# A change to a kernel

A Trainium2 kernel in raw Bass. Each change is traced through the code before it is run; then its result is given, and at the end why.

## The inputs

From the reference program:

~~~python
D_MODEL = 1024
BATCH = 1
SEQ = 512
DEPTH = 1
SSM_HEADDIM = 64
SSM_HEADS = 16
SSM_INNER = SSM_HEADS * SSM_HEADDIM
SSM_GROUPS = 2
SSM_HPG = SSM_HEADS // SSM_GROUPS
SSM_STATE = 64
CONV_K = 4
CHUNK = 128
CONV_DIM = SSM_INNER + 2 * SSM_GROUPS * SSM_STATE
ATT_HEADS = 8
ATT_HEADDIM = 128
ATT_INNER = ATT_HEADS * ATT_HEADDIM
Q_BLOCK = 128
N_BRANCHES = 2
EPS = 1e-6
IN_SPLITS = (SSM_INNER, CONV_DIM, SSM_HEADS, ATT_INNER, ATT_INNER, ATT_INNER, ATT_INNER, ATT_HEADS, N_BRANCHES * D_MODEL)
IN_COLS = int(sum(IN_SPLITS))
DEPTH_2 = 2
N_A = DEPTH_2 // 2
N_B = DEPTH_2 - N_A
N_HEADS = 16
HEAD_DIM = D_MODEL // N_HEADS
CONV_W = 31
FFN_DIM = 2816
FFN_CONV_W = 3
PLE_DIM = 256
LN_EPS = 1e-5
DN_ALPHA = (2.0 * DEPTH_2) ** 0.25
DN_BETA = (8.0 * DEPTH_2) ** -0.25
_drawn_inputs = setup_inputs
def setup_inputs(seed=0):
    out = dict(first_inputs(seed))
    for name, value in second_inputs(seed + 1).items():
        if name != "x":
            out[name + "_2"] = value
    return out
def setup_inputs(seed=0):
    import zlib
    import numpy as np
    out = dict(_drawn_inputs(seed))
    spreads = {}
    factors = {'b_ada': 8.0,
     'norm_w': 4.372,
     'conv_b': 25.32,
     'd_skip': 200.0,
     'ssm_norm_w': 6.897,
     'b_gate': 29.973,
     'a_pw1_b_2': 8.0,
     'a_dw_b_2': 6.556,
     'a_ln_g_2': 75.281,
     'a_ln_b_2': 70.806,
     'a_pw2_b_2': 24.338,
     'ffn_conv_b_2': 8.0}
    for name, (base, spread) in spreads.items():
        noise = np.random.default_rng([zlib.crc32(name.encode()), seed]).standard_normal(out[name].shape)
        drawn = base * np.exp(spread * noise) if base else spread * noise
        out[name] = __import__('jax').numpy.asarray(drawn.astype(out[name].dtype))
    for name, factor in factors.items():
        out[name] = (out[name] * factor).astype(out[name].dtype)
    return out
~~~

## The kernel

This version passes the check below. Parts that the changes do not touch are left out, as marked.

~~~python
from contextlib import ExitStack
import numpy as np
import concourse.bass as bass
from concourse import mybir
F32 = mybir.dt.float32
F32R = mybir.dt.float32r
BF16 = mybir.dt.bfloat16
ACT = mybir.ActivationFunctionType
ALU = mybir.AluOpType
AX_X = mybir.AxisListType.X
P = 128
D = 1024
T = 512
KC = D // P
# ... lines 15 to 18 left out
CONV_K = 4
XBC = SSM_INNER + 2 * SSM_GROUPS * SSM_N
XBC_C = XBC // P
FOX_HEADS = 8
# ... lines 23 to 29 stand in the diff
PLE = 256
PC = PLE // P
LN_EPS, RMS_EPS = 1e-5, 1e-6
ALPHA = float((2.0 * 2) ** 0.25)
# ... lines 34 to 46 left out
V_GROUPS, V_S = 2, 2
V_BANKS = (4, 0)
STAGES = [("xbc", XBC_C // 2), ("q", 4), ("z", 4), ("k", 4), ("ssm_out", 8), ("v", 4), ("za", 4), ("att_out", 8),
          ("w_out", 4), ("pw1", 8), ("pw2", 4), ("gate0", 4), ("up0", FC), ("down0", 4 * DOWN_S),
          ("q1", 4), ("k1", 4), ("v1", 4), ("wo", 4), ("gate1", 4), ("up1", FC), ("down1", 4 * DOWN_S)]
SLOT0, GROUP0 = {}, {}
_g = _b = 0
for _name, _n in STAGES:
    SLOT0[_name], GROUP0[_name] = _g, _b
    _g += _n
    _b += _n // DOWN_S + 1 if _name.startswith("down") else V_GROUPS if _name in ("v", "v1") else _n
NSLOTS = _g
COUNT = dict(STAGES)
# ... lines 60 to 66 stand in the diff
    _c += _n
NPAR = _c
class Step:
    def __init__(self, first, turn=0):
        self.first, self.turn = first, turn
    def val(self, mul=1, add=0):
        return mul * self.first + add + 2 * mul * self.turn
    def half(self, mul=1, add=0):
        return (mul * self.first + add) // 2 + mul * self.turn
    def odd(self, mul=1, add=0):
        return (mul * self.first + add) % 2
class Chain:
    def __init__(self, eng, sem):
        self.eng, self.sem, self.base, self.k = eng, sem, 0, 0
# ... lines 81 to 104 left out
def build(nc, w, w_ada, w_gate, c_row, w_small, w_ple, p_t, x_t, par, out):
    with ExitStack() as ctx:
        KB = 1024
        base = (nc.sbuf_base + 31) // 32 * 32
        def at(name, kb, shape, dt=F32):
            return nc.alloc_sbuf_tensor_at(name, shape, dt, offset=base + int(kb * KB))
        def sem(name):
            return ctx.enter_context(nc.semaphore(name))
# ... lines 113 to 115 left out
        RAW = at("RAW", 48, [P, 2, 16, P])
        WH = at("WH", 64, [P, 2, 16, P], F32R)
        WL = at("WL", 80, [P, 2, 16, P], F32R)
        A = 96
# ... lines 120 to 167 left out
        AW = [at(f"AW{i}", o, [P, SBC]) for i, o in enumerate((192, A + 32, A + 42, A + 37, A + 2))]
        AW_OF = [4 if h == 2 else h % 4 for h in range(SB_HEADS)]
        EXH = [at(f"EXH{i}", 26 + 5 * i, [P, SBC], F32R) for i in range(2)]
# ... lines 171 to 183 stand in the diff
        PWR = at("PWR", A + 36, [P, PC, D])
        WPH = at("WPH", A + 44, [P, PC, D], F32R)
        WPL = at("WPL", A + 52, [P, PC, D], F32R)
# ... lines 187 to 192 left out
        def small(name, shape, dt=F32):
            nonlocal o
            t = at(name, o, shape, dt)
            n = int(np.prod(shape[1:])) * (2 if dt == BF16 else 4)
            o += (n + 31) // 32 * 32 / KB
            return t
        IDENT = small("IDENT", [P, P])
        TRI = small("TRI", [P, P])
        IDB = small("IDB", [P, P], BF16)
        M_FOX = small("M_FOX", [P, P], BF16)
        M_SB = small("M_SB", [P, P], BF16)
        M_SSM = small("M_SSM", [P, P], BF16)
        ADAV = small("ADAV", [P, 3 * KC])
        GX = small("GX", [P, KC])
        GXB = small("GXB", [P, KC])
        COLS = small("COLS", [P, 8])
        MEANC, ONEC, NEGC, EPS_LN, EPS_RMS, SGN, PAIRC, CHUNKC = (COLS[:, i:i + 1] for i in range(8))
        STAT = small("STAT", [P, 3, NT * FOX_HEADS])
        DDT = small("DDT", [P, NT, SSM_HEADS])
        EL = small("EL", [P, HPG, NT])
        AEXP = small("AEXP", [P, SSM_HEADS])
# ... lines 214 to 219 stand in the diff
        SWL = at("SWL", A + 86.5, [P, KC, SMALL], F32R)
        PS = ctx.enter_context(nc.psum_tensor("PS", [P, 8, T], F32))
        NB = PS[:, 4, :]
# ... lines 223 to 226 left out
        def col(name, i=0, n=1):
            return PAR[:, PCOL[name] + i:PCOL[name] + i + n]
        def dcol(name, i):
            if isinstance(i, int):
                return col(name, i)
            return PAR[:, bass.ds(i + PCOL[name], 1)]
# ... lines 233 to 239 left out
        raw_in = [sem("raw_in0"), sem("raw_in1")]
        w_hi, w_lo = sem("w_hi"), sem("w_lo")
        slot_done = sem("slot_done")
        tok_done = sem("tok_done")
        bank_free = sem("bank_free")
# ... lines 245 to 260 left out
        zs_ready, yz_ready = sem("zs_ready"), sem("yz_ready")
        sig_ready = sem("sig_ready")
        lg_ready, nm_ready, p_exp, pn_ready, tr_ready, pt_ready, pv_done, ot_ready = (sem(s) for s in (
# ... lines 264 to 271 stand in the diff
            "ple_in", "ple_hi", "ple_lo", "pg_ready", "pg_used"))
        gc_ready, sl_ready, ff_hi, ff_lo = (sem(s) for s in ("gc_ready", "sl_ready", "ff_hi", "ff_lo"))
        tri_ready = sem("tri_ready")
# ... lines 275 to 297 left out
        def cols(h):
            return slice(h * HT, (h + 1) * HT)
        def pair(t, p, cc=slice(0, T)):
# ... lines 301 to 306 left out
        for s in ("ssm_out", "att_out", "pw1", "gate0", "gate1"):
            SIG0[s] = _n
            _n += COUNT[s]
# ... lines 310 to 317 stand in the diff
        SB_PARTS = (slice(T, SBC), slice(0, T))
        block = ctx.enter_context(nc.Block())
        @block.gpsimd
        def _(pool):
            own = Chain(pool, pool_own)
            own.did(nc.gpsimd.memset(IDENT[:], 0.0))
# ... lines 324 to 346 left out
            def ln_lo(stage, lo, src, hi):
                i = LN_AFTER[stage]
                for h in range(2):
                    for p in range(NP):
                        pool.wait_ge(lhi_ready, 2 * NP * i + NP * h + p + 1)
                        nc.gpsimd.tensor_tensor(pair(lo, p, cols(h)), pair(src, p, cols(h)),
                                                pair(hi, p, cols(h)).bitcast(F32), ALU.subtract).then_inc(ln_ready, 1)
            def weight_lo(g):
                pool.wait_ge(w_hi, g + 1)
                pool.wait_ge(w_lo, g)
                nc.gpsimd.tensor_tensor(WL[:, g % 2], RAW[:, g % 2], WH[:, g % 2].bitcast(F32),
                                        ALU.subtract).then_inc(w_lo, 1)
            def chunk_sum(c):
                pool.wait_ge(cv_ready, c + 1)
                if c < 2:
                    pool.wait_ge(cm_copy, 1)
                    nc.gpsimd.tensor_tensor(CV[:, c, :], CV[:, c, :], M0S[:], ALU.subtract).then_inc(cv_moved, 1)
# ... lines 364 to 368 left out
                else:
                    pool.wait_ge(cv_sum, c - 1)
                    first = ACCV[:, :, 0, :]
                nc.gpsimd.tensor_tensor(ACCV[:, :, 0, :], first, halves(CV[:, c, :]), ALU.add).then_inc(cv_sum, 1)
# ... lines 373 to 382 left out
            def first_lo(m):
                pool.wait_ge(hi_ready, m + 1)
                nc.gpsimd.tensor_tensor(L[:, m, :], XN[:, m, :], H[:, m, :].bitcast(F32), ALU.subtract).then_inc(h_ready, 1)
# ... lines 386 to 392 left out
            weight_lo(2)
            pool.wait_ge(gate_in, 16)
            pool.wait_ge(crow_copy, 1)
            for m in range(KC):
# ... lines 397 to 414 stand in the diff
            for h, p in ((0, 2), (0, 3), (1, 3)):
                x = pair(X, p, cols(h))
                pool.wait_ge(mr_ready, h + 1)
                pool.wait_ge(st_acc, 2 * LN_AFTER["down1"] + 2)
                own.did(nc.gpsimd.tensor_tensor(x, x, MR[:, h, 0, :].unsqueeze(1).to_broadcast([P, 2, HT]), ALU.subtract))
# ... lines 420 to 423 left out
        def _(sp):
            sp.dma_start(PAR[:], par).then_inc(par_in, 16)
            for p in (0, 2):
                sp.dma_start(pair(X, p), pair(x_t, p)).then_inc(x_in[p], 16)
            sp.dma_start(RAW[:, 0], w[0]).then_inc(raw_in[0], 16)
            for m in range(1, KC, 2):
                sp.dma_start(ADA[m][:], w_ada[m]).then_inc(ada_in[m], 16)
            sp.dma_start(SWR[:], w_small).then_inc(sw_in, 16)
            for g in (2, 3):
                sp.wait_ge(w_lo, g - 1)
# ... lines 434 to 447 stand in the diff
            sp.wait_ge(out_done, 16 * KC)
        @block.tensor
        def _(pe):
            own = None
            def product(ps, wh, wl, xh, xl, start, stop, skip=False):
                nc.tensor.matmul(ps, wh, xh, start=start, stop=False, skip_group_check=skip)
                nc.tensor.matmul(ps, wh, xl, start=False, stop=False, skip_group_check=skip)
                return nc.tensor.matmul(ps, wl, xh, start=False, stop=stop, skip_group_check=skip)
            def slot(s, stage, units, ready=None, last=True, mul=1, part=0, ks=KC, midway=None):
                g0 = SLOT0[stage] + part
                p = s.odd(mul, g0)
                b = s.odd(1, GROUP0[stage])
                pe.wait_ge(w_lo, s.val(mul, g0 + 1))
                if part == 0 and not (isinstance(s.val(), int) and s.val(1, GROUP0[stage]) < 2):
                    pe.wait_ge(bank_free, s.val(1, GROUP0[stage] - 1))
# ... lines 463 to 477 left out
            def slot_step(i, stage, units):
                j, k = divmod(i, KC)
                p, b = (SLOT0[stage] + j) % 2, (GROUP0[stage] + j) % 2
                if k == 0:
                    pe.wait_ge(w_lo, SLOT0[stage] + j + 1)
                    pe.wait_ge(bank_free, GROUP0[stage] + j - (0 if stage == "za" and j == 0 else 1))
# ... lines 484 to 492 left out
            def token_major(stage):
                kp = KC // V_S
                for j in range(COUNT[stage]):
                    g, part = divmod(j, V_S)
                    p = (SLOT0[stage] + j) % 2
                    pe.wait_ge(w_lo, SLOT0[stage] + j + 1)
                    if g == 1 and part == 0:
                        pe.wait_ge(bank_free, GROUP0[stage])
# ... lines 501 to 530 left out
            def last_slot(stage, units, ready=None):
# ... lines 532 to 534 left out
                part = per - 1
                ks = min(KC, FC - part * KC) if per > 1 else KC
                group = GROUP0[stage] + COUNT[stage] // per - (per == 1)
                pe.wait_ge(w_lo, g + 1)
                pe.wait_ge(bank_free, group - 1)
# ... lines 540 to 549 left out
            def first_slot(stage, after, units, stats_midway):
                g, b = SLOT0[stage], GROUP0[stage] % 2
                pe.wait_ge(w_lo, g + 1)
                pe.wait_ge(bank_free, GROUP0[stage] - 1)
# ... lines 554 to 581 left out
            for k in range(KC):
                pe.wait_ge(h_ready, k + 1)
                for j in range(2):
                    if k == 0:
                        pe.wait_ge(w_lo, j + 1)
# ... lines 587 to 602 left out
            def running_sums():
# ... lines 604 to 611 left out
                nc.tensor.matmul(total, ones, DA[:, :, 0:SSM_HEADS], start=False, stop=True,
                                 skip_group_check=True).then_inc(cs_ps, 1)
# ... lines 614 to 704 left out
            def y(i):
# ... lines 706 to 712 left out
                for c in range(NT):
# ... lines 714 to 718 left out
                    for u in range(2 if c else 0):
                        mm = nc.tensor.matmul(PS[u * 64:u * 64 + 64, 4 + i % 2, cc],
                                              ST[g * 64:g * 64 + 64, c - 1, (r + u) * 64:(r + u) * 64 + 64],
                                              CE[g * 64:g * 64 + 64, r + u, cc], start=False, stop=True,
                                              skip_group_check=True)
# ... lines 724 to 739 left out
            def logits(i):
                h, qb = divmod(i, NT)
                n = (qb + 1) * P
                if i < 2:
                    pe.wait_ge(bank_free, GROUP0["v"] + 1)
# ... lines 745 to 748 left out
                nc.tensor.matmul(ps[:, 0:n], QK[:, h, qb * P:n], QK[:, KC + h, 0:n], start=False, stop=False,
                                 skip_group_check=True)
                nc.tensor.matmul(ps[:, 0:n], SEL[:, 32 + h:33 + h].to_broadcast([P, P]), CSX[:, 0:n], start=False,
                                 stop=True, skip_group_check=True).then_inc(lg_ready, 1)
# ... lines 753 to 760 left out
            def values(h):
# ... lines 762 to 764 left out
                for kc in range(NT):
                    mm = nc.tensor.matmul(PS[:, 7, kc * P:T], VTOK_F[:, kc, h * P:(h + 1) * P], PT[:, kc, kc * P:T],
                                          start=kc == 0, stop=True, skip_group_check=True)
# ... lines 768 to 775 left out
                if 2 <= i < n + 2:
                    turn(i - 2)
            gemm("att_out", ((YH, YLA), hl), (ya_lo, lambda k: k + 1))
# ... lines 779 to 794 stand in the diff
                slot(Step(m), "pw1", (hl, hl))
                if m == 2:
                    pe.wait_ge(cv_ready, 1)
                    nc.tensor.matmul(M0, CHUNKC.to_broadcast([P, P]), CV[:, 0, :], start=True,
                                     stop=True).then_inc(cm_ps, 1)
                taps(m - 1)
            taps(KC - 1)
            ln_stats("conv", 0)
            ln_stats("conv", 1)
            mixed("pw2", (ylh, ylh), after="conv")
            def feed_forward(layer, mix):
                gate = f"gate{layer}"
                def ple(j):
                    if j == 1:
                        pe.wait_ge(bank_free, GROUP0[gate])
# ... lines 810 to 830 left out
                for j in range(COUNT[down] // DOWN_S):
                    for part in range(DOWN_S):
                        pe.wait_ge(ff_lo, FC * layer + min(KC * (part + 1), FC))
# ... lines 834 to 845 left out
            def zs(h):
                pb, c = (h % 2) * 64, h // 2
                r = slice(pb, pb + 64)
                if h == 0:
                    pe.wait_ge(bank_free, GROUP0["v1"] + V_GROUPS)
# ... lines 851 to 861 left out
                for kc in order:
                    mm = nc.tensor.matmul(reg[kc][:, 0:P], IDB[:], M_SB[:], start=False, stop=True,
                                          skip_group_check=True)
# ... lines 865 to 908 left out
        def _(act):
# ... lines 910 to 912 left out
            def split_hi(s, mul, g):
                if isinstance(s.val(), int) and s.val(mul, g) >= NSLOTS:
                    return
                p = s.odd(mul, g)
                act.wait_ge(raw_in[p], 16 * s.half(mul, g) + 16)
                if not (isinstance(s.val(), int) and s.val(mul, g) < 2):
                    act.wait_ge(slot_done, s.val(mul, g - 1))
                a(WH[:, p], RAW[:, p], ACT.Copy).then_inc(w_hi, 1)
            def slots(stage, body, per=0, tail=0, head=0, split_first=True):
                g0 = SLOT0[stage]
# ... lines 923 to 927 left out
            def evacuated(s, stage):
                act.wait_ge(slot_done, s.val(1, SLOT0[stage] + 1))
# ... lines 930 to 939 left out
            def norm_hi(n, dst, hi, bias=None, func=ACT.Identity, ms=range(KC)):
                for m in ms:
                    act.wait_ge(t_ready, KC * n + m + 1)
                    if bias is None:
                        a(hi[:, m, :], dst[:, m, :], ACT.Copy).then_inc(hi_ready, 1)
# ... lines 945 to 970 left out
            for m in range(KC):
# ... lines 972 to 977 left out
                a(XN[:, m, :], XN[:, m, :], ACT.Identity, bias=ADAV[:, m:m + 1],
                  scale=GX[:, m:m + 1]).then_inc(hi_ready, 1)
# ... lines 980 to 1024 left out
            def copy(stage, dst, m0, scale):
                def body(s, p):
                    evacuated(s, stage)
                    act.wait_ge(bank_free, s.val(1, GROUP0[stage]))
                    a(rows(dst, s.val(2, m0), 2), PS[:, 2 * p:2 * p + 2, :], ACT.Copy,
                      scale=scale).then_inc(bank_free, 1)
# ... lines 1031 to 1042 left out
            def z(s, p):
                evacuated(s, "z")
                act.wait_ge(bank_free, s.val(1, GROUP0["z"]))
                a(rows(ZS, s.val(2), 2), PS[:, 2 * p:2 * p + 2, :], ACT.Silu).then_inc(bank_free, 1)
# ... lines 1047 to 1056 left out
            def v_copy(stage, vtok, group):
                def body(s, p):
                    g, part = divmod(s.first, V_S)
                    if part < V_S - 1:
                        return
                    if g == 0:
                        act.wait_ge(bank_free, GROUP0[stage])
# ... lines 1064 to 1069 left out
                    ins.then_inc(bank_free, 1)
# ... lines 1071 to 1082 left out
            def p_turned(i):
# ... lines 1084 to 1087 left out
                a(PT[:, 0:qb + 1, qb * P:(qb + 1) * P],
                  PS[:, 6, 0:(qb + 1) * P].rearrange("p (k q) -> p k q", q=P), ACT.Copy).then_inc(pt_ready, 1)
            n = NT * FOX_HEADS
            def za(j):
                act.wait_ge(slot_done, SLOT0["za"] + j + 1)
                act.wait_ge(bank_free, GROUP0["za"] + j)
                b = (GROUP0["za"] + j) % 2
                a(ZA[:, 2 * j:2 * j + 2, :], PS[:, 2 * b:2 * b + 2, :], ACT.Silu).then_inc(bank_free, 1)
            def gated_hi(m):
                act.wait_ge(ya_ready, m + 1)
                a(YH[:, m, :], QK[:, m, :], ACT.Copy).then_inc(ya_hi, 1)
            def half_hi(g, half):
                u = slice(KC * half, KC * half + KC)
                if half == 0:
                    act.wait_ge(raw_in[g % 2], 16 * (g // 2) + 16)
# ... lines 1103 to 1106 left out
            for i in range(n + 2):
# ... lines 1108 to 1112 left out
                if i < n:
                    w_ = (i % NT + 1) * P
# ... lines 1115 to 1128 left out
            def att_out(s, p):
                gates("att_out", KC, "b_gate")(s, p)
                act.wait_ge(mg_ready, s.val(1, 1))
                a(rows(MH, s.val(), 1), rows(P1, s.val(), 1), ACT.Copy).then_inc(mg_hi, 1)
            slots("att_out", att_out)
            def ln_squares(stage, p):
# ... lines 1135 to 1137 left out
                else:
                    act.wait_ge(bank_free, GROUP0[stage] + p + 1)
# ... lines 1140 to 1148 left out
            def rms_std(stage, h):
# ... lines 1150 to 1152 left out
                a(PS[:, 4 + h, HT:T], VAR[:, h], ACT.Exp, scale=-0.5).then_inc(lstd_ready, 1)
            def rms_hi(stage, h, p):
                act.wait_ge(lt_ready, 2 * NP * LN_AFTER[stage] + NP * h + p + 1)
                a(pair(H, p, cols(h)), pair(X, p, cols(h)), ACT.Copy).then_inc(lhi_ready, 1)
            g0 = SLOT0["w_out"]
# ... lines 1158 to 1173 left out
            split_hi(Step(0), 1, SLOT0["pw1"] + 1)
# ... lines 1175 to 1177 left out
                act.dma_start(PWR[:], w_ple[layer]).then_inc(ple_in, 16)
                act.dma_start(PR[:], p_t[layer]).then_inc(ple_in, 16)
            def split_ple_hi(layer):
                act.wait_ge(ple_in, 32 * (layer + 1))
# ... lines 1182 to 1212 stand in the diff
                        act.wait_ge(cv_moved, c + 1)
                    else:
# ... lines 1215 to 1223 stand in the diff
            chunk_square(KC - 2)
            act.wait_ge(cp_ps, KC)
            load_ple(0)
            act.wait_ge(cv_sq_sum, KC - 4)
            for h in range(2):
                act.wait_ge(cv_ready, KC + h)
                chunk_square(KC - 1, cols(h))
            def ln_std(stage, h):
                act.wait_ge(lst_ps, 2 * LN_AFTER[stage] + h + 1)
                if stage == "down1":
                    own.did(a(MR[:, h, 0, :], PS[:, 4 + h, 0:HT], ACT.Copy))
# ... lines 1235 to 1242 left out
                a(PS[:, 4 + h, HT:T], VAR[:, h], ACT.Exp, scale=-0.5).then_inc(lstd_ready, 1)
                if stage == "down1":
                    a(MR[:, h, 1, :], VAR[:, h], ACT.Exp, scale=-0.5).then_inc(mr_ready, 1)
            def ln_out(stage, h, p, g, b):
# ... lines 1247 to 1250 left out
                a(pair(H, p, cols(h)), pair(X, p, cols(h)), ACT.Copy).then_inc(lhi_ready, 1)
            def conv_out(h, p):
# ... lines 1253 to 1256 left out
                a(pair(YH, p, cols(h)), pair(CV, p, cols(h)), ACT.Copy).then_inc(lhi_ready, 1)
# ... lines 1258 to 1264 left out
            def mixed(stage, ahead=lambda: None):
                g0 = SLOT0[stage]
# ... lines 1267 to 1279 left out
            def feed_forward(layer, mix):
                def ple(j):
                    act.wait_ge(pg_ready, KC // 2 * layer + j + 1)
                    b = ple_bank(layer, j)
                    a(PO[:, 2 * j:2 * j + 2, :], PS[:, b:b + 2, :], ACT.Copy).then_inc(pg_used, 1)
# ... lines 1285 to 1301 left out
                def gate_body(s, p):
                    evacuated(s, gate)
                    act.wait_ge(bank_free, s.val(1, GROUP0[gate]))
# ... lines 1305 to 1308 left out
                def up_body(s, p):
                    act.wait_ge(gc_ready, s.val(1, FC * layer + 1))
                    a(TT[:, p, :], TT[:, 3, :], ACT.Silu).then_inc(sl_ready, 1)
                    act.wait_ge(bank_free, s.val(1, GROUP0[up] + 1))
                    a(rows(FH, s.val(), 1), TT[:, 3:4, :], ACT.Copy).then_inc(ff_hi, 1)
# ... lines 1314 to 1316 left out
                g0 = SLOT0[down]
# ... lines 1318 to 1354 left out
            act.wait_ge(w_hi, SLOT0["q1"] + 2)
            slots("q1", q1_hi, head=COUNT["q1"], split_first=False)
            slots("k1", k1_hi, head=COUNT["k1"])
            act.wait_ge(bank_free, GROUP0["v1"])
# ... lines 1359 to 1366 left out
            def sb_out_hi(h):
                pb = (h % 2) * 64
                act.wait_ge(sb_pv, h // 2 + 1)
                a(SYH[pb:pb + 64, h // 2, :], PS[pb:pb + 64, 4 * (h % 2) + 3, :], ACT.Copy).then_inc(so_hi, 1)
# ... lines 1371 to 1389 left out
            def finished(h, p):
# ... lines 1391 to 1394 left out
                for m in (2 * p, 2 * p + 1):
                    a(X[:, m, cols(h)], X[:, m, cols(h)], ACT.Identity, bias=col("out_b", KC + m),
                      scale=col("out_g", KC + m)).then_inc(out_ready, 1)
# ... lines 1398 to 1408 left out
        def _(dve):
# ... lines 1410 to 1417 left out
            def slots(stage, body, per=0, tail=0, head=0, split_first=True):
                g0 = SLOT0[stage]
# ... lines 1420 to 1484 left out
            def xbc(s):
                p = s.odd(1, GROUP0["xbc"])
                evacuated(s, "xbc")
                for tap in range(CONV_K):
                    d = tap
                    for u in range(2):
                        m = s.val(2, u)
                        w_ = dcol("conv_w", s.val(2, u + (CONV_K - 1 - tap) * XBC_C))
# ... lines 1493 to 1613 left out
            for j in range(COUNT["k"]):
                split_lo(Step(j), 1, SLOT0["k"] + 1)
                if j == 0:
                    for m in range(KC):
                        dve.wait_ge(bank_free, GROUP0["z"] + m // 2 + 1)
# ... lines 1619 to 1631 left out
            def gated(m):
                dve.wait_ge(bank_free, GROUP0["za"] + m // 2 + 1)
                v.tensor_tensor(QK[:, m, :], QK[:, m, :], ZA[:, m, :], ALU.mult).then_inc(ya_ready, 1)
            def gated_lo(m):
                dve.wait_ge(ya_hi, m + 1)
                v.tensor_tensor(YLA[:, m, :], QK[:, m, :], YH[:, m, :].bitcast(F32), ALU.subtract).then_inc(ya_lo, 1)
# ... lines 1638 to 1640 left out
            def half_lo(g, half):
# ... lines 1642 to 1645 left out
                if half:
                    ins.then_inc(w_lo, 1)
            for i in range(n + 1):
                if i % KC in (3, 4) and i < n:
                    half_lo(SLOT0["za"] + i // KC + 1, i % KC - 3)
                if i < n:
                    w_ = (i % NT + 1) * P
# ... lines 1653 to 1656 left out
                if i:
                    j = i - 1
                    h, qb = divmod(j, NT)
                    w_ = (qb + 1) * P
# ... lines 1661 to 1682 left out
            def att_out(s, p):
# ... lines 1684 to 1687 left out
                dve.wait_ge(bank_free, s.val(1, GROUP0["att_out"] + 1))
# ... lines 1689 to 1691 left out
                v.tensor_tensor(rows(ML, s.val(), 1), p1, rows(MH, s.val(), 1).bitcast(F32),
                                ALU.subtract).then_inc(mg_lo, 1)
# ... lines 1694 to 1719 left out
            def w_out(j):
                bank = 2 * ((GROUP0["w_out"] + j) % 2)
                dve.wait_ge(slot_done, SLOT0["w_out"] + j + 1)
# ... lines 1723 to 1726 left out
                ins.then_inc(bank_free, 1)
            def w_out_half(h):
                if h == 0:
                    dve.wait_ge(half_done, SQ_OF["w_out"] + 1)
                else:
                    dve.wait_ge(slot_done, SLOT0["w_out"] + COUNT["w_out"])
# ... lines 1733 to 1737 left out
            def rms_scale(h, p):
                own.settle()
                ins = None
                for m in (2 * p, 2 * p + 1):
                    if ins and (h, p) == (0, 1):
                        ins.then_inc(bank_free, 1)
# ... lines 1744 to 1755 left out
            split_lo(Step(0), 1, SLOT0["w_out"] + 4)
# ... lines 1757 to 1764 left out
            rms_scale(0, 2)
            rms_scale(0, 3)
            ln_rstd("w_out", 1)
# ... lines 1768 to 1776 stand in the diff
                final = isinstance(s.val(), int) and s.val() == KC - 1
                dve.wait_ge(sig_ready, s.val(1, SIG0["pw1"] + 1))
                free(s, "pw1", v.scalar_tensor_tensor(rows(HC, s.val(), 1)[:, :, PAD:PAD + T],
                                                      PS[:, 2 * p:2 * p + 1, :], dcol("pw1_b", s.val()),
                                                      TT[:, p:p + 1, :], ALU.add, ALU.mult))
# ... lines 1782 to 1791 stand in the diff
                        if isinstance(s.val(), int) and s.val() == 2:
                            dve.wait_ge(cm_copy, 1)
                        ins = v.scalar_tensor_tensor(dst, src, w_, PS[:, 7:8, :], ALU.mult, ALU.subtract)
# ... lines 1795 to 1798 left out
                    elif n < 2:
                        own.did(v.tensor_scalar(dst, src, w_, None, ALU.mult))
                    else:
# ... lines 1802 to 1804 left out
                        own.did(v.scalar_tensor_tensor(cv if n == taps - 2 else dst, src, w_, dst, ALU.mult, ALU.add))
                    if n == 6 and not (isinstance(s.val(), int) and s.val() == 0):
                        dve.wait_ge(cp_ps, s.val())
                        before = rows(CV, s.val(1, -1), 1)
                        v.tensor_tensor(before, before, PS[:, 6:7, :], ALU.add).then_inc(cv_ready, 1)
                own.settle()
                own.did(v.scalar_tensor_tensor(cv, cv, dcol("dw_b", s.val()), dsts[(taps - 1) % 2], ALU.add, ALU.add))
            def ln_var(stage, h):
                dve.wait_ge(shift_sq, 2 * SHIFT_OF[stage] + h + 1)
                v.tensor_tensor(VAR[:, h], PS[:, 4 + h, HT:T], VAR[:, h], ALU.subtract).then_inc(var_ready, 1)
# ... lines 1815 to 1834 left out
            dve.wait_ge(cp_ps, KC)
            for h in range(2):
                v.tensor_tensor(last[:, cols(h)], last[:, cols(h)], PS[:, 7, cols(h)], ALU.add).then_inc(cv_ready, 1)
            for h in range(2):
                dve.wait_ge(cv_ready, KC + h)
                dve.wait_ge(cv_sum, KC - 2)
# ... lines 1841 to 1861 left out
                own.did(v.tensor_scalar(X[:, m, :], X[:, m, :], ALPHA, col("pw2_b", m), ALU.mult, ALU.add))
            def split_ple_lo(layer):
                dve.wait_ge(ple_hi, layer + 1)
                own.did(v.tensor_tensor(WPL[:], PWR[:], WPH[:].bitcast(F32), ALU.subtract))
                v.tensor_tensor(PPL[:], PR[:], PPH[:].bitcast(F32), ALU.subtract).then_inc(ple_lo, 1)
            split_ple_lo(0)
            def ln_front(stage, first=1.0, ahead=lambda: None):
                per, g0, b0 = per_group(stage), SLOT0[stage], GROUP0[stage]
# ... lines 1870 to 1874 left out
                def group(j):
# ... lines 1876 to 1881 left out
                    ins.then_inc(bank_free, 1)
                    dve.wait_ge(bank_free, b0 + j + 1)
                own.settle()
                if stage == "pw2":
                    dve.wait_ge(w_lo, g0 + 2)
                else:
                    splits(0, per)
                dve.wait_ge(slot_done, g0 + per)
# ... lines 1890 to 1893 left out
                v.tensor_tensor(pair(X, 0), pair(X, 0), shift, ALU.subtract).then_inc(d_ready, 1)
# ... lines 1895 to 1901 left out
                dve.wait_ge(slot_done, g0 + 2 * per)
# ... lines 1903 to 1909 left out
                dve.wait_ge(slot_done, g0 + 3 * per)
# ... lines 1911 to 1916 left out
                if per > 1:
                    splits(3 * per + 1, 4 * per - 1)
                    dve.wait_ge(slot_done, g0 + 4 * per - 1)
                    group(3)
                    splits(4 * per - 1, 4 * per)
            def ln_half(stage, h):
# ... lines 1923 to 1925 left out
                else:
                    dve.wait_ge(slot_done, SLOT0[stage] + COUNT[stage])
# ... lines 1928 to 1930 left out
            def ln_half_chunks(stage, h):
# ... lines 1932 to 1934 left out
                if h:
                    ins.then_inc(bank_free, 1)
                    dve.wait_ge(bank_free, GROUP0[stage] + COUNT[stage] // per + (per > 1))
# ... lines 1938 to 1985 left out
            def feed_forward(layer, mix):
# ... lines 1987 to 1997 left out
                def up_body(s, p):
# ... lines 1999 to 2003 left out
                    for d in range(FCONV_K):
                        w_ = dcol("fconv_w", s.val(1, (layer * FCONV_K + FCONV_K - 1 - d) * FC))
# ... lines 2006 to 2020 left out
                    v.tensor_tensor(rows(FL, s.val(), 1), c, rows(FH, s.val(), 1).bitcast(F32),
                                    ALU.subtract).then_inc(ff_lo, 1)
# ... lines 2023 to 2027 left out
            dve.wait_ge(raw_in[g % 2], 16 * (g // 2) + 16)
            dve.wait_ge(slot_done, g - 1)
            v.tensor_copy(WH[:, g % 2], RAW[:, g % 2]).then_inc(w_hi, 1)
# ... lines 2031 to 2052 left out
            for i in range(SB_HEADS + 2):
                if i < SB_HEADS:
# ... lines 2055 to 2064 left out
                    for n, cc in enumerate(SB_PARTS):
                        dve.wait_ge(sp_hi, 2 * i + n + 1)
                        v.tensor_tensor(EXL[i % 2][:, cc], ex[:, cc], EXH[i % 2][:, cc].bitcast(F32),
                                        ALU.subtract).then_inc(sp_lo, 1)
                for h in (i - 4, i - 3) if i >= 4 and i % 2 == 0 else (i - 3, i - 2) if i == SB_HEADS + 1 else ():
                    pb = (h % 2) * 64
                    dve.wait_ge(so_hi, h + 1)
                    v.tensor_tensor(SYL[pb:pb + 64, h // 2, :], PS[pb:pb + 64, 4 * (h % 2) + 3, :],
                                    SYH[pb:pb + 64, h // 2, :].bitcast(F32), ALU.subtract).then_inc(so_lo, 1)
# ... lines 2074 to 2081 left out
def _slots(i):
# ... lines 2083 to 2092 left out
    pw1 = i["a_pw1_w_2"][0]
# ... lines 2094 to 2100 left out
    out = [np.stack(s, axis=1) for part in parts for s in part]
    return np.stack(out).reshape(NSLOTS, P, 2 * KC * P)
def _params(i):
    col = lambda a: np.asarray(a).reshape(-1, P).T
    rows = {
        "norm_w": i["norm_w"], "b_ada": i["b_ada"], "conv_w": i["conv_w"], "conv_b": i["conv_b"],
        "d_skip": np.repeat(i["d_skip"], SSM_P), "ssm_norm_w": i["ssm_norm_w"], "b_gate": i["b_gate"],
        "final_norm_w": i["final_norm_w"], "pw1_b": i["a_pw1_b_2"], "dw_w": i["a_dw_w_2"], "dw_b": i["a_dw_b_2"],
        "ln_g": i["a_ln_g_2"], "ln_b": i["a_ln_b_2"], "pw2_b": i["a_pw2_b_2"], "mix_g": i["ln_mix_g_2"],
        "mix_b": i["ln_mix_b_2"], "fconv_w": i["ffn_conv_w_2"], "fconv_b": i["ffn_conv_b_2"],
        "out_g": i["ln_ffn_g_2"], "out_b": i["ln_ffn_b_2"],
    }
    par = np.zeros((P, NPAR), np.float32)
# ... lines 2114 to 2119 stand in the diff
    return par
def kernel(**inputs):
    import concourse.bacc as bacc
    from concourse.bass_utils import run_bass_kernel_spmd
    i = {k: np.asarray(a) for k, a in inputs.items()}
    chunks = lambda a: a.reshape(-1, P, a.shape[-1]).transpose(1, 0, 2)
    rows_of = lambda part: i["w_ada"][:, part * D:(part + 1) * D].T.reshape(KC, P, D)
    w_small = np.zeros((D, SMALL), np.float32)
    w_small[:, 0:SSM_HEADS] = i["w_in"][:, DT0:DT0 + SSM_HEADS]
    w_small[:, 32:SMALL] = i["w_in"][:, FL0:FL0 + FOX_HEADS]
    arrays = {
        "w": _slots(i),
        "w_ada": np.stack([rows_of(1), rows_of(0)], axis=2),
# ... lines 2133 to 2147 left out
~~~

## The check

Each version is built for the chip and then run in the instruction-level simulator with its race detector on. The run must end, and the outputs must be finite and agree with the reference within bounds. A version can fail by a data race, a semaphore race, a deadlock, NaN or inf, wrong values, a read of memory that it has not written, or a refusal by the build. The simulator fills memory that was never written with NaN and refuses most reads of bytes that still belong to an earlier tile.

## Change 1, to the kernel above

~~~diff
--- before.py
+++ after.py
@@ -23,7 +23,9 @@
 SB_HEADS, SB_DIM = 16, 64
 DW_K = 31
 PAD = DW_K - 1
-PE_TAPS, PE_LAST = 9, 13
+TAPS, QUADS = 4, 4
+PE_TAPS = TAPS * QUADS
+HSW = T + TAPS * (QUADS - 1)
 FFN = 2816
 FC = FFN // P
 FCONV_K = 3
@@ -60,7 +62,7 @@
 PCOL, _c = {}, 0
 for _name, _n in [("norm_w", KC), ("b_ada", 3 * KC), ("conv_w", CONV_K * XBC_C), ("conv_b", XBC_C),
                   ("d_skip", KC), ("ssm_norm_w", KC), ("b_gate", 2 * KC), ("final_norm_w", KC), ("pw1_b", 2 * KC),
-                  ("dw_w", DW_K * KC), ("dw_b", KC), ("ln_g", KC), ("ln_b", KC), ("pw2_b", KC), ("mix_g", 2 * KC),
+                  ("dw_w", DW_K * KC), ("dw_s", KC * QUADS * 4), ("dw_b", KC), ("ln_g", KC), ("ln_b", KC), ("pw2_b", KC), ("mix_g", 2 * KC),
                   ("mix_b", 2 * KC), ("fconv_w", 2 * FCONV_K * FC), ("fconv_b", 2 * FC), ("out_g", 2 * KC),
                   ("out_b", 2 * KC), ("small_b", 1), ("a_log", SSM_HEADS)]:
     PCOL[_name] = _c
@@ -171,13 +173,11 @@
         EXL = [at(f"EXL{i}", 36 + 5 * i, [P, SBC], F32R) for i in range(2)]
         HC = at("HC", A + 0, [P, KC, PAD + T])
         CV = at("CV", A + 20, [P, KC, T])
-        DG = at("DG", A + 36, [P, 2, 2, PE_LAST, P], F32R)
-        M0S = at("M0S", A + 62, [P, T])
+        DG = at("DG", A + 36, [P, 2, QUADS, P])
+        HS = at("HS", A + 44, [P, 2, 4, HSW])
+        M0S = at("M0S", 192, [P, T])
         ACCV = at("ACCV", A + 84, [P, 2, 2, HT])
         SQV = at("SQV", A + 88, [P, 2, T])
-        DW = at("DW", A + 64, [P, 2, PE_LAST * KC], F32R)
-        HCH = at("HCH", A + 68, [P, 2, PAD + T], F32R)
-        HCL = at("HCL", A + 73, [P, 2, PAD + T], F32R)
         FH = at("FH", A + 0, [P, FC, T], F32R)
         FL = at("FL", A + 44, [P, FC, T], F32R)
         PPL = at("PPL", A + 88, [P, PC, T], F32R)
@@ -214,6 +214,7 @@
         CSX = small("CSX", [P, T], F32R)
         SEL = small("SEL", [P, 64], F32R)
         TRIR = small("TRIR", [P, P + 1], F32R)
+        I32 = small("I32", [P, 32])
         assert base + o * KB <= nc.sbuf_usable_end, (o, (nc.sbuf_usable_end - base) / KB)
         SWR = at("SWR", A + 84, [P, KC, SMALL])
         SWH = at("SWH", A + 85.25, [P, KC, SMALL], F32R)
@@ -264,8 +265,8 @@
             "lg_ready", "nm_ready", "p_exp", "pn_ready", "tr_ready", "pt_ready", "pv_done", "ot_ready"))
         za_ready, ya_ready, ya_hi, ya_lo = (sem(s) for s in ("za_ready", "ya_ready", "ya_hi", "ya_lo"))
         mg_ready, mg_hi, mg_lo = sem("mg_ready"), sem("mg_hi"), sem("mg_lo")
-        hc_hi, hc_lo, dw_hi, dw_lo, dg_ready, cp_ps, cv_ready, cv_sum = (sem(s) for s in (
-            "hc_hi", "hc_lo", "dw_hi", "dw_lo", "dg_ready", "cp_ps", "cv_ready", "cv_sum"))
+        hs_in, i32_ready, dg_ready, cp_ps, cv_ready, cv_sum = (sem(s) for s in (
+            "hs_in", "i32_ready", "dg_ready", "cp_ps", "cv_ready", "cv_sum"))
         sele_ready = sem("sele_ready")
         cst_ready, csp_ps, csx_hi, csx_lo = sem("cst_ready"), sem("csp_ps"), sem("csx_hi"), sem("csx_lo")
         ple_in, ple_hi, ple_lo, pg_ready, pg_used = (sem(s) for s in (
@@ -310,8 +311,6 @@
         K_PART = [range(0), range(0, 4), range(4, 8), range(0)]
         GATE_LAG = 3
         FIRST_LO = True
-        def pe_taps(s):
-            return PE_LAST if isinstance(s.val(), int) and s.val() == KC - 1 else PE_TAPS
         def ple_bank(layer, j):
             return 2 * ((GROUP0[f"gate{layer}"] + 1) % 2) if j % 2 else 6
         SB_OFF = {0: 0, 1: T, 3: T + 3 * P, 2: 2 * T}
@@ -397,18 +396,13 @@
                 nc.gpsimd.tensor_tensor(GA[:, m, :], GA[:, m, :], CROWS[:], ALU.mult).then_inc(gate_mul, 1)
             ln_lo("w_out", L, X, H)
             for m in range(KC):
-                if m:
-                    weight_lo(SLOT0["pw1"] + m + 1)
+                weight_lo(SLOT0["pw1"] + m + 2)
                 if m >= 2:
                     chunk_sum(m - 2)
-                pool.wait_ge(hc_hi, m + 1)
-                nc.gpsimd.tensor_tensor(HCL[:, m % 2, :], HC[:, m, :], HCH[:, m % 2, :].bitcast(F32),
-                                        ALU.subtract).then_inc(hc_lo, 1)
                 if m >= 2:
                     chunk_squares(m - 2)
             chunk_sum(KC - 2)
             chunk_squares(KC - 2)
-            weight_lo(SLOT0["pw2"] + 1)
             ln_lo("conv", YL, CV, YH)
             for stage in ("pw2", "down0", "wo"):
                 ln_lo(stage, L, X, H)
@@ -434,14 +428,29 @@
                 sp.dma_start(RAW[:, g % 2], w[g]).then_inc(raw_in[g % 2], 16)
             sp.wait_ge(ada_ready, KC // 2)
             sp.dma_start(GA[:], w_gate).then_inc(gate_in, 16)
-            n = NSLOTS - 4
-            with sp.Fori(0, n // 2) as t:
-                for i in range(2):
-                    sp.wait_ge(w_lo, 2 * t + (i + 3))
-                    sp.dma_start(RAW[:, i], w[2 * t + (i + 4)]).then_inc(raw_in[i], 16)
-            if n % 2:
-                sp.wait_ge(w_lo, NSLOTS - 2)
-                sp.dma_start(RAW[:, 0], w[NSLOTS - 1]).then_inc(raw_in[0], 16)
+            def load(g):
+                sp.wait_ge(w_lo, g - 1)
+                sp.dma_start(RAW[:, g % 2], w[g]).then_inc(raw_in[g % 2], 16)
+            def loads(g0, g1):
+                with sp.Fori(0, (g1 - g0) // 2) as t:
+                    for i in range(2):
+                        sp.wait_ge(w_lo, 2 * t + (g0 + i - 1))
+                        sp.dma_start(RAW[:, (g0 + i) % 2], w[2 * t + (g0 + i)]).then_inc(raw_in[(g0 + i) % 2], 16)
+                if (g1 - g0) % 2:
+                    load(g1 - 1)
+            def stack(m):
+                sp.wait_ge(bank_free, GROUP0["pw1"] + m + 1)
+                if m >= 2:
+                    sp.wait_ge(cp_ps, m - 1)
+                for g in range(4):
+                    for k in range(TAPS):
+                        sp.dma_start(HS[32 * k:32 * k + 32, m % 2, g, :],
+                                     HC[32 * g:32 * g + 32, m, k:k + HSW]).then_inc(hs_in, 16)
+            loads(4, SLOT0["pw1"] + 2)
+            for m in range(KC):
+                load(SLOT0["pw1"] + 2 + m)
+                stack(m)
+            loads(SLOT0["pw2"] + 2, NSLOTS)
             for n, (h, p) in enumerate(((0, 0), (0, 1), (0, 2), (1, 0), (0, 3), (1, 1), (1, 2), (1, 3))):
                 sp.wait_ge(out_ready, 2 * (n + 1))
                 sp.dma_start(pair(out, p, cols(h)), pair(X, p, cols(h))).then_inc(out_done, 16)
@@ -779,16 +788,18 @@
             mixed("w_out", ((MH, ML), (MH, ML)), (mg_lo, lambda k: k + 1))
             def taps(m):
                 p = m % 2
-                n = PE_LAST if m == KC - 1 else PE_TAPS
                 pe.wait_ge(dg_ready, m + 1)
-                pe.wait_ge(hc_lo, m + 1)
+                pe.wait_ge(hs_in, 16 * 4 * TAPS * (m + 1))
                 if m == KC - 1:
                     pe.wait_ge(cm_done, 1)
                 elif m:
                     pe.wait_ge(cv_ready, m)
-                for k in range(n):
-                    mm = product(PS[:, 6 + m // (KC - 1), :], DG[:, p, 0, k, :], DG[:, p, 1, k, :], HCH[:, p, k:k + T],
-                                 HCL[:, p, k:k + T], k == 0, k == n - 1)
+                for q in range(QUADS):
+                    for g in range(4):
+                        r = slice(32 * g, 32 * g + 32)
+                        mm = nc.tensor.matmul(PS[r, 6 + m // (KC - 1), :], DG[:, p, q, r],
+                                              HS[:, p, g, TAPS * q:TAPS * q + T], start=q == 0, stop=q == QUADS - 1,
+                                              skip_group_check=True)
                 mm.then_inc(cp_ps, 1)
             first_slot("pw1", "w_out", (hl, hl), True)
             for m in range(1, KC):
@@ -1182,31 +1193,22 @@
                 a(WPH[:], PWR[:], ACT.Copy)
                 a(PPH[:], PR[:], ACT.Copy).then_inc(ple_hi, 1)
             tables("sigmoid_and_others")
-            a(DW[:, 0, :], col("dw_w", 0, PE_LAST * KC), ACT.Copy).then_inc(dw_hi, 1)
-            def diagonals(s):
-                p = s.odd()
-                if not (isinstance(s.val(), int) and s.val() < 2):
-                    act.wait_ge(cp_ps, s.val(1, -1))
-                for part in range(2):
-                    for k in range(pe_taps(s)):
-                        m = s.val(1, k * KC)
-                        w_ = DW[:, part, m:m + 1] if isinstance(m, int) else DW[:, part, bass.ds(m, 1)]
-                        ins = a(DG[:, p, part, k, :], IDENT[:], ACT.Identity, scale=w_.bitcast(F32))
+            def diagonals(m):
+                if m >= 2:
+                    act.wait_ge(cp_ps, m - 1)
+                for q in range(QUADS):
+                    for g in range(4):
+                        ins = a(DG[:, m % 2, q, 32 * g:32 * g + 32], I32[:], ACT.Identity,
+                                scale=col("dw_s", (QUADS * m + q) * 4 + g))
                 ins.then_inc(dg_ready, 1)
             def chunk_square(m, cc=slice(0, T)):
                 a(SQV[:, m % 2, cc], CV[:, m, cc], ACT.Square).then_inc(cv_sq, 1)
             def pw1(m):
-                if m == 0:
-                    act.wait_ge(dw_lo, 1)
-                else:
-                    split_hi(Step(0), 1, SLOT0["pw1"] + m + 1)
-                diagonals(Step(m))
                 gates("pw1", KC, "pw1_b")(Step(m), (GROUP0["pw1"] + m) % 2)
                 if m == 2:
                     act.wait_ge(cm_ps, 1)
                     a(M0S[:], M0, ACT.Copy).then_inc(cm_copy, 1)
-                act.wait_ge(bank_free, GROUP0["pw1"] + m + 1)
-                a(HCH[:, m % 2, :], HC[:, m, :], ACT.Copy).then_inc(hc_hi, 1)
+                split_hi(Step(0), 1, SLOT0["pw1"] + m + 2)
                 c = m - 2
                 if c >= 0:
                     if c < 2:
@@ -1215,9 +1217,12 @@
                         act.wait_ge(cv_ready, c + 1)
                         act.wait_ge(cv_sq_sum, c - 1)
                     chunk_square(c)
+                if m + 1 < KC:
+                    diagonals(m + 1)
+            act.wait_ge(i32_ready, 1)
+            diagonals(0)
             for m in range(KC):
                 pw1(m)
-            split_hi(Step(0), 1, SLOT0["pw2"] + 1)
             tables("sqrt_and_others")
             act.wait_ge(cv_ready, KC - 1)
             act.wait_ge(cv_sq_sum, KC - 3)
@@ -1768,9 +1773,7 @@
             for p in range(NP):
                 rms_scale(1, p)
             own.did(v.memset(HC[:, :, 0:PAD], 0.0))
-            dve.wait_ge(dw_hi, 1)
-            v.tensor_tensor(DW[:, 1, :], col("dw_w", 0, PE_LAST * KC), DW[:, 0, :].bitcast(F32),
-                            ALU.subtract).then_inc(dw_lo, 1)
+            v.tensor_tensor(I32[:], SEL[:, 0:32].bitcast(F32), SEL[:, 32:64].bitcast(F32), ALU.add).then_inc(i32_ready, 1)
             def pw1(s):
                 p = s.odd(1, GROUP0["pw1"])
                 early = isinstance(s.val(), int) and s.val() < 2
@@ -1782,10 +1785,10 @@
                 dve.wait_ge(bank_free, s.val(1, GROUP0["pw1"] + 1))
                 hc = rows(HC, s.val(), 1)
                 dsts = (PS[:, 4:5, :], PS[:, 5:6, :])
-                taps = DW_K - pe_taps(s)
+                taps = DW_K - PE_TAPS
                 cv = rows(CV, s.val(), 1)
                 for n in range(taps):
-                    k = pe_taps(s) + n
+                    k = PE_TAPS + n
                     w_ = dcol("dw_w", s.val(1, k * KC))
                     src, dst = hc[:, :, k:k + T], dsts[n % 2]
                     if n == 0 and not early:
@@ -2114,6 +2117,8 @@
     for name, a in rows.items():
         c = col(a)
         par[:, PCOL[name]:PCOL[name] + c.shape[1]] = c
+    dw = np.asarray(i["a_dw_w_2"]).reshape(DW_K, KC, 4, 32)[0:PE_TAPS].reshape(QUADS, TAPS, KC, 4, 32)
+    par[:, PCOL["dw_s"]:PCOL["dw_s"] + KC * QUADS * 4] = dw.transpose(1, 4, 2, 0, 3).reshape(P, KC * QUADS * 4)
     par[0:SSM_HEADS, PCOL["small_b"]] = i["dt_bias"]
     par[32:32 + FOX_HEADS, PCOL["small_b"]] = i["b_f"]
     par[:, PCOL["a_log"]:PCOL["a_log"] + SSM_HEADS] = np.asarray(i["a_log"]).reshape(1, SSM_HEADS)
~~~

### Trace

1. Hunks in order.
 - Constants: `TAPS, QUADS = 4, 4`, `PE_TAPS` = 16, `HSW` = 512 + 12 = 524.
 - `PCOL`: new `dw_s`, 8·4·4 = 128 columns.
 - Buffers: `DG` becomes [P,2,4,128] F32 at A+36. `HS` [P,2,4,524] goes at A+44. `M0S` moves to 192. `DW`, `HCH` and `HCL` go. `I32` [P,32] is new.
 - Semaphores: `hs_in` and `i32_ready` replace `hc_hi`, `hc_lo`, `dw_hi` and `dw_lo`. `pe_taps` goes.
 - Pool: `weight_lo` is renumbered and the HCL subtract is dropped.
 - SP: `load`, `loads` and `stack`.
 - PE: `taps` becomes 16 plain fp32 matmuls into bank 6, or bank 7 for m = 7.
 - ACT: `diagonals`, reordered splits, no HCH copy.
 - DVE: builds `I32`; its taps start at k = 16.
 - Host: fills `dw_s`.

2. Sizes. `DG` is 2·4·128·4 = 4096 bytes per partition, A+36 to A+40. `HS` is 2·4·524·4 = 16768 bytes, A+44 to A+60.375. The old `DG` was 2·2·13·512 = 26624 bytes, A+36 to A+62, so both lie inside the old range. `M0S` at 192 starts at A+96; its other tenants besides `AW0` stand in lines left out. The small area grows by at least 128 bytes for `I32`, and where `PAR` lies is not printed, so the total cannot be formed.

3. Are the DMA shapes legal? The source is `HC[32 * g:32 * g + 32, m, k:k + HSW]`; the largest end is 3 + 524 = 527, below PAD+T = 542. The destination is partitions 32k to 32k+31 and 524 columns. Dim 0 alone carries partitions on both sides. The shapes fit.

4. Are the matmuls legal? Stationary `DG[:, p, q, r]` is 128 by 32, moving `HS[:, p, g, 4q:4q+512]` is 128 by 512; the last window ends at 12 + 512 = 524. Output `PS[r, 6 + ...]` starts at 0, 32, 64 or 96, is 512 fp32 wide, and is one bank. `start=q == 0` clears only the written quadrant, by the Trainium skill's PSUM page, so four groups in four quadrants of one bank are independent. For partition 32k+j, tap 4q+k and channel 32g+j, HS holds HC at offset k + 4q. The host transposition gives dims (tap, j, KC, quad, g), matching `(QUADS * m + q) * 4 + g`. The arithmetic agrees.

5. Does `I32` hold the folded identity? It is `SEL[:, 0:32]` plus `SEL[:, 32:64]`; it requires a one wherever p mod 32 equals the column. The writes to `SEL` are left out, so this stays open and carries no verdict.

6. Slots. The xbc stage has 1280/128/2 = 5, so pw1 starts at 5+4+4+4+8+4+4+8+4 = 45 and pw2 at 53. `loads(4, 47)` covers 4 to 46: 21 pairs and `load(46)`. The loop loads 47 to 54, then `loads(55, NSLOTS)` goes on. Every slot is loaded once and parity is `g % 2`. Pool now splits 47 to 54, formerly 47 to 53 and then 54. ACT's `split_hi` also covers 47 to 54. Coverage is complete.

7. Could SP, ACT and PE lock? At m = 0 SP loads 47 after `w_lo` reaches 46, then `stack(0)` waits for the bank release of pw1 group 0. That release needs no slot later than 46. At m = 3 `stack(3)` waits `cp_ps` ≥ 2, meaning taps(1), which needs stack(1) and `dg_ready` ≥ 2. ACT gives the latter in `diagonals(1)` at the end of pw1(0). At m = 7 `stack(7)` needs taps(5). Each wait points to earlier work; no cycle appears.

8. Removed waits. Formerly `diagonals` followed `dw_lo`, a DVE increment after `rms_scale`; `i32_ready` stands at the same DVE point. `hc_lo` ordered PE after HC; `hs_in` now does, through `bank_free`. Reuse of `DG` and `HS` for m ≥ 2 waits `cp_ps` ≥ m − 1, which is taps(m−2) finished on the same half. Those overwrites are closed.

9. Does `hs_in` say which stack landed? Each `stack` issues 16 DMAs, each `.then_inc(hs_in, 16)`, so 256 per stack, all on one semaphore. PE waits `16 * 4 * TAPS * (m + 1)`: 256 for taps(0), 512 for taps(1), 2048 for taps(7). The question is whether `stack(1)` can be issued before the wait for 256 is met. SP never waits on `hs_in`. `stack(1)` waits only `bank_free` ≥ GROUP0["pw1"] + 2, with no `cp_ps` wait because m < 2. On PE `slot(Step(1), "pw1", ...)` comes before `taps(0)`. DVE's pw1(0) skips its `cp_ps` wait since it excludes `s.val() == 0`. So the release of group 1 does not depend on taps(0).

10. `stack(1)` may therefore be in flight beside `stack(0)`. By the Trainium skill's DMA page, each transfer's engines post +1 separately and completion is not FIFO per issuing engine; two DMAs in flight sharing one semaphore let a later one's increments fill an earlier one's count. `hs_in` can reach 256 with part of `stack(0)` missing; PE would then read unfilled bytes of `HS[:, 0]`.

11. A middle trip, m = 4. `stack(5)` waits `bank_free` for pw1 group 5 and `cp_ps` ≥ 4, which is taps(3). DVE before that release waits in pw1(4) for `cp_ps` ≥ 4, again taps(3). Neither requires taps(4), whose wait is 1280. So increments of `stack(5)` can meet it too. On the last trip m = 7 no later stack exists, so 2048 is the full total and sound. The flaw holds for taps(0) to taps(6).

12. Does another line order them? `load(48)` before `stack(1)` waits `w_lo` ≥ 47, the split of slot 46, also ahead of taps(0) or independent of it. By contrast `raw_in` and `x_in` are separate semaphores per `RAW` half or pair. Nothing closes the case.

13. Weighing. The shared `hs_in` has waits that different increments can meet, in an order that the program permits at every trip but the last. The stale `HS` read is its consequence, so the semaphore race ranks first. The `SEL` contents, the space total and the tenants at 192 stay unseen. The forecast is that the race detector will report a semaphore race on `hs_in`.

Verdict before the run: it fails with a semaphore race (chance of passing: 12 in 100).

### Result

The version failed with a semaphore race.

~~~text
SemaphoreRace: SP (I-463) increments semaphore 195:hs_in from 256 to 272 and is not ordered after PE (I-3317)'s wait for it >= 256, which can be met by SP (I-444) (incremented it to 16), SP (I-445) (incremented it to 32), SP (I-446) (incremented it to 48), SP (I-447) (incremented it to 64), SP (I-448) (incremented it to 80), SP (I-449) (incremented it to 96), SP (I-450) (incremented it to 112), SP (I-451) (incremented it to 128), SP (I-452) (incremented it to 144), SP (I-453) (incremented it to 160), SP (I-454) (incremented it to 176), SP (I-455) (incremented it to 192), SP (I-456) (incremented it to 208), SP (I-457) (incremented it to 224), SP (I-458) (incremented it to 240), SP (I-459) (incremented it to 256) and also by SP (I-445) (incremented it to 32), SP (I-446) (incremented it to 48), SP (I-447) (incremented it to 64), SP (I-448) (incremented it to 80), SP (I-449) (incremented it 
~~~

## Trying a fix

Steps 9 and 10 found it. PE (I-3317) is taps(0)'s wait for `hs_in` >= 256; SP I-444 to I-459 are the 16 transfers of stack(0), and I-463, from 256 to 272, is stack(1)'s first. One semaphore per `HS` half separates them.

~~~diff
--- before.py
+++ after.py
@@ -266,6 +266,7 @@
         za_ready, ya_ready, ya_hi, ya_lo = (sem(s) for s in ("za_ready", "ya_ready", "ya_hi", "ya_lo"))
         mg_ready, mg_hi, mg_lo = sem("mg_ready"), sem("mg_hi"), sem("mg_lo")
-        hs_in, i32_ready, dg_ready, cp_ps, cv_ready, cv_sum = (sem(s) for s in (
-            "hs_in", "i32_ready", "dg_ready", "cp_ps", "cv_ready", "cv_sum"))
+        hs_in = [sem("hs_in0"), sem("hs_in1")]
+        i32_ready, dg_ready, cp_ps, cv_ready, cv_sum = (sem(s) for s in (
+            "i32_ready", "dg_ready", "cp_ps", "cv_ready", "cv_sum"))
         sele_ready = sem("sele_ready")
         cst_ready, csp_ps, csx_hi, csx_lo = sem("cst_ready"), sem("csp_ps"), sem("csx_hi"), sem("csx_lo")
@@ -446,5 +447,5 @@
                     for k in range(TAPS):
                         sp.dma_start(HS[32 * k:32 * k + 32, m % 2, g, :],
-                                     HC[32 * g:32 * g + 32, m, k:k + HSW]).then_inc(hs_in, 16)
+                                     HC[32 * g:32 * g + 32, m, k:k + HSW]).then_inc(hs_in[m % 2], 16)
             loads(4, SLOT0["pw1"] + 2)
             for m in range(KC):
@@ -790,5 +791,5 @@
                 p = m % 2
                 pe.wait_ge(dg_ready, m + 1)
-                pe.wait_ge(hs_in, 16 * 4 * TAPS * (m + 1))
+                pe.wait_ge(hs_in[m % 2], 16 * 4 * TAPS * (m // 2 + 1))
                 if m == KC - 1:
                     pe.wait_ge(cm_done, 1)
~~~

For m >= 2, `stack(m)` waits `cp_ps` >= m - 1, so taps(m - 2) and its wait on the same semaphore precede every new increment. Each half receives four stacks, and the waits are 256, 512, 768 and 1024. One more semaphore is used, still fewer than before the change. The contents of `SEL` behind `I32` and the tenants beside `M0S` at 192 remain unseen and could hide a second fault; a pass is still more likely. Chance of passing: 72 in 100.

The patched version passed the check.

The run confirms the repair in the simulator only; it was not run on a chip. The patch cures the fault: each `HS` half has its own count, and nothing waits that did not wait before. `stack(1)` may still be in flight beside `stack(0)`, so no overlap is given up, only one more semaphore.

## Why change 1 failed

The deciding rule is on the Trainium skill's DMA page: DMAs in flight that share a semaphore can fill each other's count, and completion is not FIFO per issuing engine. Before the change `taps` waited for `hc_lo`, which Pool raised once per trip with compute instructions, each increment ordered after the ones already counted. By that page a chip could read an `HS` half not yet fully landed; no chip run is shown.

The trace in hindsight. The forecast before the first run was right. Steps 9 and 10 decided it, and step 11 carries it to later trips: `taps(4)` waits for 256 · 5 = 1280, while the waits before `stack(5)` ask for no more than `cp_ps` ≥ 4, which is `taps(3)`, and the release of pw1 group 5.

Step 5 left the contents of `SEL` open, and step 2 the small-area total and the tenants near 192. The patched version keeps those lines and passes in the simulator, which settles them for the check. The stale `HS` read named in step 13 follows from the same wait and goes with the repair.

To carry over. When several DMAs feed a double buffer and count on one semaphore, check whether the next buffer's DMAs can be issued before the consumer's wait is met. If they can, either give each half its own semaphore and let the reuse of a half wait for its consumer, or keep one semaphore and order the next buffer's DMAs after the consumer's wait or after the increments which that wait counts. The second way gives up the overlap of the two transfers.
